# A change to a kernel

A Trainium2 kernel in Tile for eight cores. Each change is traced through the code before it is run; then its result is given, and at the end why.

## The reference

~~~python
import jax, jax.numpy as jnp
from jax import lax
import numpy as np
D_MODEL = 1024
BATCH = 1
SEQ = 2048
DEPTH = 1
GRID_W = 64
Q_BLOCK = 128
ROPE_THETA = 10000.0
EPS = 1e-6
D_MIX = D_MODEL
A_HEAD_DIM = 64
A_WIDTH = D_MIX // 2
A_HEADS = A_WIDTH // A_HEAD_DIM
A_KV_HEADS = 2
B_WIDTH = D_MIX - A_WIDTH
B_V_HEAD_DIM = 128
B_HEADS = B_WIDTH // B_V_HEAD_DIM
B_NOPE_DIM = 64
B_ROPE_DIM = 32
B_QK_DIM = B_NOPE_DIM + B_ROPE_DIM
B_Q_RANK = 384
B_KV_RANK = 256
_SIZES = (
    A_WIDTH,
    A_KV_HEADS * A_HEAD_DIM,
    A_KV_HEADS * A_HEAD_DIM,
    A_WIDTH,
    B_Q_RANK,
    B_KV_RANK,
    B_ROPE_DIM,
    B_WIDTH,
)
N_IN = int(sum(_SIZES))
_SPLITS = tuple(int(v) for v in np.cumsum(_SIZES)[:-1])
kernel_name = "hybrid_gqa_mla_parallel_groups"
def rms_norm(x, g):
    xf = x.astype(jnp.float32)
    y = xf * lax.rsqrt(jnp.mean(xf * xf, axis=-1, keepdims=True) + EPS)
    return (y * g.astype(jnp.float32)).astype(x.dtype)
def axial_rope_tables(seq_len, dim):
    rows = seq_len // GRID_W
    row = jnp.repeat(jnp.arange(rows, dtype=jnp.float32), GRID_W)
    col = jnp.tile(jnp.arange(GRID_W, dtype=jnp.float32), rows)
    half = dim // 2
    inv = 1.0 / (ROPE_THETA ** (jnp.arange(0, half, 2, dtype=jnp.float32) / half))
    ang_r = row[:, None] * inv[None, :]
    ang_c = col[:, None] * inv[None, :]
    return jnp.cos(ang_r), jnp.sin(ang_r), jnp.cos(ang_c), jnp.sin(ang_c)
def _rotate(xh, cos, sin):
    x1, x2 = jnp.split(xh, 2, axis=-1)
    return jnp.concatenate([x1 * cos - x2 * sin, x1 * sin + x2 * cos], axis=-1)
def apply_axial_rope(x, tables):
    cr, sr, cc, sc = tables
    xf = x.astype(jnp.float32)
    xr, xc = jnp.split(xf, 2, axis=-1)
    out = jnp.concatenate([_rotate(xr, cr, sr), _rotate(xc, cc, sc)], axis=-1)
    return out.astype(x.dtype)
def blocked_attention(q, k, v):
    bsz, n_heads, s_len, dk = q.shape
    n_kv = k.shape[1]
    grp = n_heads // n_kv
    dv = v.shape[-1]
    nb = s_len // Q_BLOCK
    scale = 1.0 / float(np.sqrt(dk))
    qb = q.reshape(bsz, n_kv, grp, nb, Q_BLOCK, dk).transpose(3, 0, 1, 2, 4, 5)
    def one_block(qblk):
        s = jnp.einsum('bkgqd,bksd->bkgqs', qblk, k).astype(jnp.float32) * scale
        p = jax.nn.softmax(s, axis=-1).astype(v.dtype)
        return jnp.einsum('bkgqs,bksd->bkgqd', p, v)
    out = lax.map(one_block, qb)
    out = out.transpose(1, 0, 4, 2, 3, 5)
    return out.reshape(bsz, s_len, n_heads * dv)
def setup_float32(seed: int = 0) -> dict:
    key = jax.random.key(0)
    ks = jax.random.split(key, 16)
    f32 = jnp.float32
    def w(k, shape, fan_in):
        return jax.random.normal(k, shape, f32) * (fan_in ** -0.5)
    def gain(k, shape):
        return 1.0 + 0.02 * jax.random.normal(k, shape, f32)
    return {
        "x": jax.random.normal(ks[0], (BATCH, SEQ, D_MODEL), f32),
        "norm_in": gain(ks[1], (DEPTH, D_MODEL)),
        "w_in": w(ks[2], (DEPTH, D_MODEL, N_IN), D_MODEL),
        "a_q_norm": gain(ks[3], (DEPTH, A_HEAD_DIM)),
        "a_k_norm": gain(ks[4], (DEPTH, A_HEAD_DIM)),
        "b_cq_norm": gain(ks[5], (DEPTH, B_Q_RANK)),
        "b_ckv_norm": gain(ks[6], (DEPTH, B_KV_RANK)),
        "w_uq": w(ks[7], (DEPTH, B_Q_RANK, B_HEADS * B_QK_DIM), B_Q_RANK),
        "w_ukv": w(ks[8], (DEPTH, B_KV_RANK, B_HEADS * (B_NOPE_DIM + B_V_HEAD_DIM)), B_KV_RANK),
        "b_q_norm": gain(ks[9], (DEPTH, B_QK_DIM)),
        "b_k_norm": gain(ks[10], (DEPTH, B_QK_DIM)),
        "w_out": w(ks[11], (DEPTH, D_MIX, D_MODEL), D_MIX),
    }
def reference_float32(x, norm_in, w_in, a_q_norm, a_k_norm, b_cq_norm, b_ckv_norm,
              w_uq, w_ukv, b_q_norm, b_k_norm, w_out):
    bsz, s_len, _ = x.shape
    rope_a = axial_rope_tables(s_len, A_HEAD_DIM)
    rope_b = axial_rope_tables(s_len, B_ROPE_DIM)
    h = x
    for l in range(DEPTH):
        xn = rms_norm(h, norm_in[l])
        proj = jnp.einsum('bsd,dn->bsn', xn, w_in[l])
        a_q, a_k, a_v, a_g, b_cq, b_ckv, b_kr, b_g = jnp.split(proj, _SPLITS, axis=-1)
        q = a_q.reshape(bsz, s_len, A_HEADS, A_HEAD_DIM).transpose(0, 2, 1, 3)
        k = a_k.reshape(bsz, s_len, A_KV_HEADS, A_HEAD_DIM).transpose(0, 2, 1, 3)
        v = a_v.reshape(bsz, s_len, A_KV_HEADS, A_HEAD_DIM).transpose(0, 2, 1, 3)
        q = apply_axial_rope(rms_norm(q, a_q_norm[l]), rope_a)
        k = apply_axial_rope(rms_norm(k, a_k_norm[l]), rope_a)
        y_a = blocked_attention(q, k, v)
        c_q = rms_norm(b_cq, b_cq_norm[l])
        c_kv = rms_norm(b_ckv, b_ckv_norm[l])
        qb = jnp.einsum('bsr,rn->bsn', c_q, w_uq[l]).reshape(bsz, s_len, B_HEADS, B_QK_DIM)
        kvb = jnp.einsum('bsr,rn->bsn', c_kv, w_ukv[l]).reshape(
            bsz, s_len, B_HEADS, B_NOPE_DIM + B_V_HEAD_DIM)
        k_nope, vb = jnp.split(kvb, [B_NOPE_DIM], axis=-1)
        k_rope = jnp.broadcast_to(b_kr[:, :, None, :], (bsz, s_len, B_HEADS, B_ROPE_DIM))
        kb = jnp.concatenate([k_nope, k_rope], axis=-1)
        qb = rms_norm(qb, b_q_norm[l]).transpose(0, 2, 1, 3)
        kb = rms_norm(kb, b_k_norm[l]).transpose(0, 2, 1, 3)
        qb = jnp.concatenate([qb[..., :B_NOPE_DIM],
                              apply_axial_rope(qb[..., B_NOPE_DIM:], rope_b)], axis=-1)
        kb = jnp.concatenate([kb[..., :B_NOPE_DIM],
                              apply_axial_rope(kb[..., B_NOPE_DIM:], rope_b)], axis=-1)
        vb = vb.transpose(0, 2, 1, 3)
        y_b = blocked_attention(qb, kb, vb)
        y = jnp.concatenate([y_a * jax.nn.silu(a_g), y_b * jax.nn.silu(b_g)], axis=-1)
        h = h + jnp.einsum('bsm,md->bsd', y, w_out[l])
    return h
_drawn_inputs = setup_float32
def setup_float32(seed=0):
    import zlib
    import numpy as np
    out = dict(_drawn_inputs(seed))
    spreads = {}
    factors = {'norm_in': 8.0,
     'a_q_norm': 8.0,
     'a_k_norm': 8.0,
     'b_cq_norm': 8.0,
     'b_ckv_norm': 8.0,
     'b_q_norm': 8.0,
     'b_k_norm': 8.0}
    for name, (base, spread) in spreads.items():
        noise = np.random.default_rng([zlib.crc32(name.encode()), seed]).standard_normal(out[name].shape)
        drawn = base * np.exp(spread * noise) if base else spread * noise
        out[name] = __import__('jax').numpy.asarray(drawn.astype(out[name].dtype))
    for name, factor in factors.items():
        out[name] = (out[name] * factor).astype(out[name].dtype)
    return out
def setup_inputs():
    return {k: jnp.asarray(v).astype(jnp.bfloat16) for k, v in setup_float32(0).items()}
def reference(**inputs):
    out = reference_float32(**{k: v.astype(jnp.float32) for k, v in inputs.items()})
    return jax.tree.map(lambda v: v.astype(jnp.bfloat16), out)
~~~

## The kernel

This version passes the check below.

~~~python
import numpy as np
import concourse.bass as bass
import concourse.tile as tile
from concourse import mybir
from concourse.libnrt import PhysicalAddress, get_dma_mask_from_physical, logical_to_physical_core_id
F32 = mybir.dt.float32
F16 = mybir.dt.float16
BF16 = mybir.dt.bfloat16
AF = mybir.ActivationFunctionType
ALU = mybir.AluOpType
AX = mybir.AxisListType
S = 2048
D = 1024
EPS = 1e-6
NH = 8
NB = 4
GRID_W = 64
VW = 2 * 65 + 4 * 129
def input_shard_spec():
    return {"x": (None, ("core_a", "core_b", "hbm"), None)}
def _rope_tables():
    def tab(dim):
        half = dim // 2
        inv = 1.0 / (10000.0 ** (np.arange(0, half, 2, dtype=np.float64) / half))
        tok = np.arange(S)
        row = (tok // GRID_W)[:, None] * inv[None, :]
        col = (tok % GRID_W)[:, None] * inv[None, :]
        c = np.concatenate([np.cos(row), np.cos(row), np.cos(col), np.cos(col)], 1)
        s = np.concatenate([-np.sin(row), np.sin(row), -np.sin(col), np.sin(col)], 1)
        return c, s
    ca, sa = tab(64)
    cb, sb = tab(32)
    t = np.concatenate([ca, sa, cb, sb], 1).astype(np.float32)
    return t.reshape(8, 2, 128, 192).transpose(0, 2, 1, 3).copy()
def kernel(tc, ins, outs):
    from contextlib import ExitStack
    with ExitStack() as es:
        _kernel(tc, ins, outs, es)
def _kernel(tc, ins, outs, es):
    nc = tc.nc
    groups = [list(range(8))]
    rope_d = nc.inline_tensor(_rope_tables().reshape(8 * 128, 384), name="rope_tab")
    id_d = nc.inline_tensor(np.eye(128, dtype=np.float16), name="ident16")
    import ml_dtypes
    idb_d = nc.inline_tensor(np.eye(128).astype(ml_dtypes.bfloat16), name="identb16")
    x, w_in, w_uq, w_ukv, w_out, out = ins["x"], ins["w_in"], ins["w_uq"], ins["w_ukv"], ins["w_out"], outs[0]
    cst = es.enter_context(tc.tile_pool(name="cst", bufs=1))
    wk = es.enter_context(tc.tile_pool(name="wk", bufs=2))
    ps = es.enter_context(tc.tile_pool(name="ps", bufs=1, space=bass.MemoryType.PSUM))
    PSB = {"s": 3, "p1": 2, "am": 3}
    def drop(tl):
        held_am.discard(slot_of[tl[:].name][1])
    held_am = set()
    def bank(tag, shape=(128, 512), dt=F32, hold=False):
        if tag == "am":
            i = min((k for k in range(3) if k not in held_am), key=lambda k: slots[tag][k])
            tl = ps.tile(list(shape), dt, name="bk_am", tag=f"am{i}", bufs=1)
            if hold:
                held_am.add(i)
        else:
            tl = ps.tile(list(shape), dt, name="bk_" + tag, tag=tag, bufs=PSB[tag])
            i = min(range(PSB[tag]), key=lambda k: slots[tag][k])
        nm = tl[:].name
        slots[tag][i] += 0.01
        last_use[nm] = slots[tag][i] + 0.06
        slot_of[nm] = (tag, i)
        return tl
    nc.scalar.preload_act_table_set("natural_log_exp_and_others")
    es.enter_context(tc.manual_schedule())
    free = {"pe": 0.6, "act": 0.2, "dve": 0.2, "pool": 0.5, "dma": 1.2}
    writes = {}
    last_use = {}
    stage_end = [0.0]
    def region(ap):
        pitch, n = ap.ap[0]
        off = ap.offset if isinstance(ap.offset, int) else 0
        ext = sum((c - 1) * abs(st) for st, c in ap.ap[1:]) + 1
        p0, f0 = off // pitch, off % pitch
        return p0, p0 + n, f0, f0 + ext
    def ready(ap):
        r, t = region(ap), 0.0
        for q, e in writes.get(ap.name, ()):
            if e > t and r[0] < q[1] and q[0] < r[1] and r[2] < q[3] and q[2] < r[3]:
                t = e
        return t
    def wrote(ap, e):
        w = writes.setdefault(ap.name, [])
        w.append((region(ap), e))
        if len(w) > 96:
            del w[0]
    def cols(ap):
        n = 1
        for d in ap.shape[1:]:
            n *= d
        return n
    class _Q:
        def __init__(self, eng, key):
            self._e, self._k = eng, key
        def __getattr__(self, nm):
            fn = getattr(self._e, nm)
            key = self._k
            def call(*args, **kw):
                aps = [v for v in list(args) + list(kw.values()) if isinstance(v, bass.AP)]
                outs_ = [aps[0]] + [kw[k] for k in ("accum_out",) if k in kw]
                ins_ = [v for v in aps if all(v is not o for o in outs_)]
                n = max(cols(v) for v in aps[:2])
                psum = any(v.name.startswith("bk_") for v in aps)
                wide = psum or any(v.dtype == F32 for v in aps)
                if key == "pe":
                    n = cols(kw["rhs"]) if "rhs" in kw else 128
                    d = 0.0
                elif key == "act":
                    d = 0.05 + n * 0.836e-3 + (0.093 if "accum_out" in kw else 0.0) + (0.135 if "bias" in kw and not isinstance(kw["bias"], float) else 0.0)
                elif key == "dve":
                    d = 0.068 + n * (1.042e-3 if wide else 0.522e-3)
                else:
                    d = 0.1 + n * (0.85e-3 if nm == "memset" else 2.1e-3)
                t = free[key]
                for v in ins_:
                    t = max(t, ready(v) + (0.07 if key == "pe" else 0.12))
                for v in outs_:
                    t = max(t, last_use.get(v.name, 0.0) if key == "pe" else 0.0)
                if key == "pe":
                    k = int((t - 0.6) / 3.41)
                    d = n * (0.513e-3 if tick.get(k - 1, 0) >= 3060 else 0.83e-3)
                    tick[k] = tick.get(k, 0) + n
                free[key] = e = t + d
                for v in outs_:
                    wrote(v, e)
                for v in aps:
                    if v.name in slot_of:
                        tag, i = slot_of[v.name]
                        slots[tag][i] = max(slots[tag][i], e)
                stage_end[0] = max(stage_end[0], e)
                return fn(*args, **kw)
            return call
    tick = {}
    slots = {k: [0.0] * v for k, v in PSB.items()}
    slot_of = {}
    V_, A_, P_, T_ = _Q(nc.vector, "dve"), _Q(nc.scalar, "act"), _Q(nc.gpsimd, "pool"), _Q(nc.tensor, "pe")
    SY_ = nc.sync
    def dma_in(dst, src, dur, after=-1.0):
        free["dma"] = max(free["dma"], after + 1.4) + dur
        wrote(dst, free["dma"] + 0.95)
        return SY_.dma_start(out=dst, in_=src)
    xb = cst.tile([128, 2, D], BF16, name="xb")
    gi = cst.tile([8, 128], BF16, name="gi")
    gm = cst.tile([5, 128], BF16, name="gm")
    ident = cst.tile([128, 128], F16, name="ident")
    identb = cst.tile([128, 128], BF16, name="identb")
    nc.scalar.dma_start(out=gi[:], in_=ins["norm_in"][0, :].rearrange("(j p) -> j p", p=128))
    nc.scalar.dma_start(out=identb[:], in_=idb_d[:, :])
    for t in range(2):
        dma_in(xb[:, t, :], x[0, t * 128:(t + 1) * 128, :], 0.8)
    W = cst.tile([128, 8, 2464], BF16, name="W")
    wv = w_in[0].rearrange("(j p) n -> p j n", p=128)
    def load_w(a, b, after=-1.0):
        for j in range(8):
            wrote(W[:, j, a:b], max(free["dma"], after + 1.4) + (b - a) * 0.0062 + 0.95)
        free["dma"] = max(free["dma"], after + 1.4) + (b - a) * 0.0062
        return nc.sync.dma_start(out=W[:, :, a:b], in_=wv[:, :, a:b])
    pid = nc.gpsimd.partition_id()
    rope = cst.tile([128, 2, 192], F32, name="rope")
    nc.gpsimd.dma_start(out=rope[:].rearrange("p t f -> p (t f)"), in_=rope_d[bass.ds(pid * 128, 128), :])
    nc.gpsimd.dma_start(out=gm[0:2, :], in_=ins["b_ckv_norm"][0, :].rearrange("(j p) -> j p", p=128))
    nc.gpsimd.dma_start(out=gm[2:5, :], in_=ins["b_cq_norm"][0, :].rearrange("(j p) -> j p", p=128))
    grow = cst.tile([1, 128], BF16, name="grow")
    growb = cst.tile([1, 192], BF16, name="growb")
    nc.scalar.dma_start(out=grow[:, 64:128], in_=ins["a_k_norm"][:, :])
    nc.scalar.dma_start(out=grow[:, 0:64], in_=ins["a_q_norm"][:, :])
    free["dma"] += 0.2
    load_w(512, 768)
    free["dma"] += 0.6
    load_w(0, 256)
    load_w(256, 512)
    nc.sync.dma_start(out=ident[:], in_=id_d[:, :])
    free["dma"] += 0.2
    nc.sync.dma_start(out=growb[:, 96:192], in_=ins["b_k_norm"][:, :])
    nc.sync.dma_start(out=growb[:, 0:96], in_=ins["b_q_norm"][:, :])
    load_w(1664, 1952)
    wukv = cst.tile([128, 2, 768], BF16, name="wukv")
    dma_in(wukv[:], w_ukv[0].rearrange("(j p) n -> p j n", p=128), 1.2)
    wuq = cst.tile([128, 3, 384], BF16, name="wuq")
    wo = cst.tile([128, 8, D], BF16, name="wo")
    KA = cst.tile([128, 8, 2, 256], F16, name="KA")
    KB = cst.tile([128, 8, 4, 256], F16, name="KB")
    VA = cst.tile([128, 8, 2, 130], BF16, name="VA")
    VB = cst.tile([128, 8, 2, 516], BF16, name="VB")
    kaS = cst.tile([64, 2, 256], F16, name="kaS")
    kbS = cst.tile([96, 4, 256], F16, name="kbS")
    vaS = cst.tile([128, 2, 130], BF16, name="vaS")
    vbS = cst.tile([128, 2, 516], BF16, name="vbS")
    QA = cst.tile([128, 8, 256], F16, name="QA")
    QB = cst.tile([128, 4, 256], F16, name="QB")
    SG = cst.tile([128, 2, D], F32, name="SG")
    ZA = [cst.tile([128, 2, 128], F16, name=f"ZA{i}") for i in range(2)]
    ZB = [cst.tile([128, 128], F16, name=f"ZB{i}") for i in range(2)]
    ones1 = cst.tile([1, 128], BF16, name="ones1")
    epsb = cst.tile([128, 1], F32, name="epsb")
    ONES = float(np.array([0x3C003C00], np.uint32).view(np.float32)[0])
    wz = cst.tile([128, 512], BF16, name="wz")
    V_.memset(wz[:].bitcast(F32), 0.0)
    V_.memset(epsb[:], EPS)
    def warm(n, c=512):
        pwz = bank("p1" if n > 4 else "am")
        for _ in range(n):
            T_.matmul(pwz[:, 0:c], lhsT=wz[:, 0:128], rhs=wz[:, 0:c], start=True, stop=True)
    warm(8)
    V_.memset(KA[64:128].rearrange("p a b c -> p (a b c)").bitcast(F32), ONES)
    V_.memset(ones1[:], 1.0)
    V_.memset(QA[64:128].rearrange("p a b -> p (a b)").bitcast(F32), 0.0)
    for t in range(2):
        V_.memset(vaS[:, t, :].rearrange("p (k c) -> p k c", c=65)[:, :, 64:65], -1.0)
        V_.memset(vbS[:, t, :].rearrange("p (k c) -> p k c", c=129)[:, :, 128:129], -1.0)
    def fill(ap, val):
        P_.memset(ap.bitcast(F32), val)
    cc_cm = tc.collective(replica_groups=groups, shared_outs=[KA[0:64], VA[:], VB[:], KB[0:96]], sems=4)
    cc = cc_cm.__enter__()
    sm = cc.sems
    def bcast(i, dst, src, pat):
        free["dma"] = max(free["dma"], ready(src) + 0.6) + (1.46, 1.48, 5.87, 4.37)[i]
        wrote(dst, free["dma"] + 0.35)
        return cc.remote_dma_broadcast_einops(dst, src, remote_sem=sm[i], repeat="R p f -> S p R f")
    xT = cst.tile([128, 2, 8, 128], F16, name="xT")
    gcol = cst.tile([128, 13], F32, name="gcol")
    gt = cst.tile([128, 320], F32, name="gt")
    pg = bank("s", (128, 8), BF16)
    ssx = cst.tile([128, 2], F32, name="ssx")
    rx = cst.tile([128, 2], F32, name="rx")
    lnx = cst.tile([128, 2], F32, name="lnx")
    rxs = {n: cst.tile([128, 2], F32, name=f"rx{n}") for n in (64, 256, 384)}
    nrx = cst.tile([128, 2], F32, name="nrx")
    pxt = [bank("am" if i < 3 else "s", (128, 4, 128), BF16) for i in range(4)]
    def sqx(t):
        junk = wk.tile([128, D], BF16, name="junk", tag="junk")
        A_.activation(junk[:], xb[:, t, :], AF.Square, accum_out=ssx[:, t:t + 1])
    sqx(0)
    sqx(1)
    T_.transpose(pg[:], gi[:], identb[0:8, 0:8])
    V_.tensor_copy(gcol[:, 0:8], pg[:])
    for i in range(4):
        t, j0 = i // 2, 4 * (i % 2)
        for j in range(4):
            T_.transpose(pxt[i][:, j, :], xb[:, t, (j0 + j) * 128:(j0 + j + 1) * 128], identb[:])
        if i != 1:
            V_.tensor_tensor(xT[:, t, j0:j0 + 4, :], pxt[i][:], gcol[:, j0:j0 + 4].unsqueeze(2).to_broadcast([128, 4, 128]), op=ALU.mult)
        else:
            for j in range(4):
                A_.activation(xT[:, 0, 4 + j, :], pxt[1][:, j, :], AF.Copy, scale=gcol[:, 4 + j:5 + j])
    T16 = cst.tile([128, 2, 4, 2, 96], F16, name="T16")
    def mk_tables(idx, goff, n, rdim, coff):
        no = n - rdim
        if no:
            P_.tensor_copy(T16[:, :, idx, 0, 0:no], gt[:, goff:goff + no].unsqueeze(1).to_broadcast([128, 2, no]))
        P_.tensor_tensor(T16[:, :, idx, 0, no:n], rope[:, :, coff:coff + rdim],
                         gt[:, goff + no:goff + n].unsqueeze(1).to_broadcast([128, 2, rdim]), op=ALU.mult)
        c = rdim // 4
        for a in range(2):
            for b in range(2):
                o = (2 * a + b) * c
                so = goff + no + (2 * a + 1 - b) * c
                P_.tensor_tensor(T16[:, :, idx, 1, no + o:no + o + c], rope[:, :, coff + rdim + o:coff + rdim + o + c],
                                 gt[:, so:so + c].unsqueeze(1).to_broadcast([128, 2, c]), op=ALU.mult)
    A_.activation(lnx[:], ssx[:], AF.Ln, bias=epsb[:], scale=1.0 / D)
    A_.activation(rx[:], lnx[:], AF.Exp, scale=-0.5)
    for n in (64, 256, 384):
        V_.tensor_scalar_mul(rxs[n][:], rx[:], float(1.0 / np.sqrt(n)))
    V_.tensor_scalar_mul(lnx[:], lnx[:], -0.5)
    V_.tensor_scalar_mul(nrx[:], rx[:], -1.0)
    def proj(ap, t, a, b):
        for j in range(8):
            T_.matmul(ap, lhsT=xT[:, t, j, :], rhs=W[:, j, a:b], start=(j == 0), stop=(j == 7), skip_group_check=True)
    def proj_g(ap, t, a, b):
        for j in range(8):
            T_.matmul(ap, lhsT=xT[:, t, j, :], rhs=W[:, j, a:b], start=(j == 0), stop=(j == 7), skip_group_check=True)
            if j % 2:
                yield "h"
    def rstd(ss, n, tag):
        r = wk.tile([128, n], F32, name="rstd", tag=tag)
        A_.activation(r[:], ss, AF.Ln, bias=epsb[:])
        A_.activation(r[:], r[:], AF.Exp, scale=-0.5)
        return r
    def norm_rope(src, H, Dh, rdim, idx, t, o, rr, fast=False, sb=False, sqt=None, done=None):
        no = Dh - rdim
        hs = None if sb else "h"
        sq = wk.tile([128, H, Dh], F32, name="sq", tag="sq")[:] if sqt is None else sqt.rearrange("p (h d) -> p h d", h=H)
        A_.activation(sq, src, AF.Square, scale=rxs[64][:, t:t + 1] if rr else float(Dh ** -0.5))
        yield hs, 1.2
        ss = wk.tile([128, H], F32, name="ss", tag="ss")
        V_.tensor_reduce(ss[:], sq, axis=AX.X, op=ALU.add)
        yield hs, 1.4
        r = wk.tile([128, H], F32, name="rq", tag="rq")
        A_.activation(r[:], ss[:], AF.Ln, bias=epsb[:])
        if rr:
            A_.activation(r[:], r[:], AF.Exp, scale=-0.5, bias=lnx[:, t:t + 1])
        else:
            A_.activation(r[:], r[:], AF.Exp, scale=-0.5)
        yield hs, 1.2
        E_ = V_ if fast else P_
        qn = wk.tile([128, H, Dh], F16, name="qn", tag="qn")
        (P_ if sb else V_).tensor_tensor(qn[:], src, r[:].unsqueeze(2).to_broadcast([128, H, Dh]), op=ALU.mult)
        if done is not None:
            done()
        yield None, (0.3 if sb else 1.0)
        E_.tensor_tensor(o, qn[:], T16[:, t, idx, 0, 0:Dh].unsqueeze(1).to_broadcast([128, H, Dh]), op=ALU.mult)
        t2 = wk.tile([128, H, rdim], F16, name="t2", tag="t2")
        t2v = t2[:].rearrange("p h (a b c) -> p h a b c", a=2, b=2)
        qv = qn[:, :, no:Dh].rearrange("p h (a b c) -> p h a b c", a=2, b=2)
        Ts = T16[:, t, idx, 1, no:Dh].rearrange("p (a b c) -> p a b c", a=2, b=2)
        for b in range(2):
            E_.tensor_tensor(t2v[:, :, :, b, :], qv[:, :, :, 1 - b, :], Ts[:, :, b, :].unsqueeze(1).to_broadcast([128, H, 2, rdim // 4]), op=ALU.mult)
        E_.tensor_tensor(o[:, :, no:Dh], o[:, :, no:Dh], t2[:], op=ALU.add)
        yield None, (1.3 if fast else 3.2)
    def run(g):
        for _ in g:
            pass
    def qa_half(t, g, src, fast=False):
        qo = wk.tile([128, 4, 64], F16, name="qo", tag="qo")
        yield from norm_rope(src.rearrange("p (h d) -> p h d", h=4), 4, 64, 64, 0, t, qo[:], True, fast, not fast)
        pt = bank("am", (64, 4, 128), F16)
        for h in range(4):
            T_.transpose(pt[:, h, :], qo[:, h, :], ident[:])
        if fast:
            V_.tensor_copy(QA[0:64, 4 * g:4 * g + 4, t * 128:(t + 1) * 128], pt[:])
        else:
            A_.copy(QA[0:64, 4 * g:4 * g + 4, t * 128:(t + 1) * 128], pt[:])
        yield None
    pA = bank("s", (128, 2, 256))
    for t in range(2):
        proj(pA[:, t, :], t, 512, 768)
    pg2 = bank("s", (128, 128))
    T_.matmul(pg2[:], lhsT=ones1[:], rhs=grow[:], start=True, stop=True)
    pqa = bank("p1", (128, 256))
    proj(pqa[:], 0, 0, 256)
    kv4 = pA[:].rearrange("p t (h d) -> p t h d", d=64)
    sqk = wk.tile([128, 2, 2, 64], F32, name="sqk", tag="sqk")
    for t in range(2):
        A_.activation(sqk[:, t], kv4[:, t, 0:2, :], AF.Square, scale=rxs[64][:, t:t + 1])
    A_.copy(gt[:, 64:128], pg2[:, 64:128])
    A_.activation(gt[:, 0:64], pg2[:, 0:64], AF.Copy, scale=0.125)
    mk_tables(1, 64, 64, 64, 0)
    mk_tables(0, 0, 64, 64, 0)
    gq0 = qa_half(0, 0, pqa[:], True)
    next(gq0)
    ssk = wk.tile([128, 2, 2], F32, name="ssk", tag="ssk")
    V_.tensor_reduce(ssk[:], sqk[:], axis=AX.X, op=ALU.add)
    next(gq0)
    rk = wk.tile([128, 4], F32, name="rk", tag="rk")
    A_.activation(rk[:], ssk[:].rearrange("p t h -> p (t h)"), AF.Ln, bias=epsb[:])
    for t in range(2):
        A_.activation(rk[:, 2 * t:2 * t + 2], rk[:, 2 * t:2 * t + 2], AF.Exp, scale=-0.5, bias=lnx[:, t:t + 1])
    next(gq0)
    pqb = bank("p1", (128, 256))
    proj(pqb[:], 0, 256, 512)
    kn = wk.tile([128, 2, 2, 64], F16, name="kn", tag="kn")
    V_.tensor_tensor(kn[:], kv4[:, :, 0:2, :], rk[:].rearrange("p (t h) -> p t h", t=2).unsqueeze(3).to_broadcast([128, 2, 2, 64]), op=ALU.mult)
    for t in range(2):
        A_.activation(vaS[:, t, :].rearrange("p (k c) -> p k c", c=65)[:, :, 0:64], kv4[:, t, 2:4, :], AF.Copy, scale=rx[:, t:t + 1])
    q0s = cst.tile([128, 256], F32, name="q0s")
    A_.copy(q0s[:], pqb[:])
    ko = wk.tile([128, 2, 2, 64], F16, name="ko", tag="ko")
    kt2 = wk.tile([128, 2, 2, 64], F16, name="kt2", tag="kt2")
    V_.tensor_tensor(ko[:], kn[:], T16[:, :, 1, 0, 0:64].unsqueeze(2).to_broadcast([128, 2, 2, 64]), op=ALU.mult)
    for a in range(2):
        for b in range(2):
            o, so = (2 * a + b) * 16, (2 * a + 1 - b) * 16
            V_.tensor_tensor(kt2[:, :, :, o:o + 16], kn[:, :, :, so:so + 16],
                             T16[:, :, 1, 1, o:o + 16].unsqueeze(2).to_broadcast([128, 2, 2, 16]), op=ALU.mult)
    V_.tensor_tensor(ko[:], ko[:], kt2[:], op=ALU.add)
    next(gq0)
    next(gq0)
    warm(2)
    ptk = bank("am", (64, 2, 256), F16)
    for t in range(2):
        for h in range(2):
            T_.transpose(ptk[:, h, t * 128:(t + 1) * 128], ko[:, t, h, :], ident[:])
    ka_last = A_.copy(kaS[:], ptk[:])
    pL = [bank("s", (128, 288)) for t in range(2)]
    proj(pL[0][:], 0, 1664, 1952)
    run(gq0)
    proj(pL[1][:], 1, 1664, 1952)
    n0 = bcast(0, KA[0:64].rearrange("p r k t -> p r (k t)"), kaS[:].rearrange("p k t -> p (k t)"), None)
    n1 = bcast(1, VA[:].rearrange("p r t f -> p r (t f)"), vaS[:].rearrange("p t f -> p (t f)"), None)
    DEP = mybir.DependencyInfo(mybir.DependencyClass.Sync, mybir.DependencyReason.DATA)
    i1 = load_w(1280, 1664)
    i2 = dma_in(wuq[:], w_uq[0].rearrange("(j p) n -> p j n", p=128), 0.9)
    i3 = load_w(768, 1280)
    for ii in (i1, i2, i3):
        tc.add_manual_dep(ii.ins, ka_last.ins.name, DEP, reason="loads behind the exchange")
    for z in ZA:
        fill(z[:].rearrange("p a b -> p (a b)"), 0.0)
    ssc = cst.tile([128, 2], F32, name="ssc")
    kr = cst.tile([128, 2, 32], F32, name="kr")
    sskr = cst.tile([128, 2], F32, name="sskr")
    rc = wk.tile([128, 2], F32, name="rc", tag="rc")
    cn = cst.tile([128, 2, 256], F16, name="cn")
    cT = cst.tile([128, 2, 2, 128], F16, name="cT")
    sq4 = cst.tile([128, 2, 4, 64], F32, name="sq4")
    knr = cst.tile([128, 2, 4, 64], F32, name="knr")
    krr = cst.tile([128, 2, 32], F32, name="krr")
    kr2 = cst.tile([128, 2, 32], F32, name="kr2")
    ss4 = cst.tile([128, 2, 4], F32, name="ss4")
    kb = cst.tile([128, 2, 4, 96], F16, name="kb")
    knn = cst.tile([128, 2, 4, 64], F16, name="knn")
    for t in range(2):
        sqc = wk.tile([128, 256], BF16, name="sqc", tag="junk")
        A_.activation(sqc[:], pL[t][:, 0:256], AF.Square, scale=rxs[256][:, t:t + 1], accum_out=ssc[:, t:t + 1])
    A_.activation(rc[:], ssc[:], AF.Ln, bias=epsb[:])
    for t in range(2):
        A_.activation(rc[:, t:t + 1], rc[:, t:t + 1], AF.Exp, scale=-0.5, bias=lnx[:, t:t + 1])
    pg2b = bank("am", (128, 192))
    pg3 = bank("s", (128, 5), BF16)
    T_.matmul(pg2b[:], lhsT=ones1[:], rhs=growb[:], start=True, stop=True)
    T_.transpose(pg3[:], gm[:], identb[0:5, 0:5])
    for t in range(2):
        A_.activation(cn[:, t, :], pL[t][:, 0:256], AF.Copy, scale=rc[:, t:t + 1])
    A_.copy(gcol[:, 8:13], pg3[:])
    A_.activation(gt[:, 128:224], pg2b[:, 0:96], AF.Copy, scale=float(1.0 / np.sqrt(96.0)))
    A_.copy(gt[:, 224:320], pg2b[:, 96:192])
    for t in range(2):
        A_.activation(kr[:, t, :], pL[t][:, 256:288], AF.Copy, scale=rx[:, t:t + 1])
    mk_tables(3, 224, 96, 32, 128)
    def lat():
        ptc = bank("am", (128, 2, 2, 128), F16)
        for t in range(2):
            for j in range(2):
                T_.transpose(ptc[:, t, j, :], cn[:, t, j * 128:(j + 1) * 128], ident[:])
        for j in range(2):
            A_.activation(cT[:, :, j, :], ptc[:, :, j, :], AF.Copy, scale=gcol[:, 8 + j:9 + j])
        yield None, 1.0
        for t in range(2):
            for i in range(2):
                pu = bank("am", (128, 384))
                for j in range(2):
                    T_.matmul(pu[:], lhsT=cT[:, t, j, :], rhs=wukv[:, j, i * 384:(i + 1) * 384], start=(j == 0), stop=(j == 1))
                puv = pu[:].rearrange("p (h d) -> p h d", h=2)
                A_.activation(sq4[:, t, 2 * i:2 * i + 2, :], puv[:, :, 0:64], AF.Square, scale=float(96.0 ** -0.5))
                vb_last = A_.copy(vbS[:, t, 258 * i:258 * (i + 1)].rearrange("p (k c) -> p k c", c=129)[:, :, 0:128], puv[:, :, 64:192])
                A_.copy(knr[:, t, 2 * i:2 * i + 2, :], puv[:, :, 0:64])
                yield None, 0
        i2 = load_w(1952, 2464)
        tc.add_manual_dep(i2.ins, vb_last.ins.name, DEP, reason="load behind the exchange")
        for t in range(2):
            sq3 = wk.tile([128, 32], F32, name="sq3", tag="sq3")
            A_.activation(sq3[:], kr[:, t, :], AF.Square, scale=float(96.0 ** -0.5), accum_out=sskr[:, t:t + 1])
        n2 = bcast(2, VB[:].rearrange("p r t f -> p r (t f)"), vbS[:].rearrange("p t f -> p (t f)"), None)
        P_.tensor_tensor(krr[:], kr[:], T16[:, :, 3, 0, 64:96], op=ALU.mult)
        for a in range(2):
            for b in range(2):
                o, so = (2 * a + b) * 8, (2 * a + 1 - b) * 8
                P_.tensor_tensor(kr2[:, :, o:o + 8], kr[:, :, so:so + 8], T16[:, :, 3, 1, 64 + o:64 + o + 8], op=ALU.mult)
        P_.tensor_tensor(krr[:], krr[:], kr2[:], op=ALU.add)
        fill(QB[96:128].rearrange("p a b -> p (a b)"), 0.0)
        mk_tables(2, 128, 96, 32, 128)
        yield "d", 0
        V_.tensor_reduce(ss4[:], sq4[:], axis=AX.X, op=ALU.add)
        V_.tensor_tensor(ss4[:], ss4[:], sskr[:].unsqueeze(2).to_broadcast([128, 2, 4]), op=ALU.add)
        yield None, 1.2
        r4 = rstd(ss4[:].rearrange("p t h -> p (t h)"), 8, "r4")
        r4v = r4[:].rearrange("p (t h) -> p t h", t=2)
        yield None, 0.9
        V_.tensor_tensor(knn[:], knr[:], r4v.unsqueeze(3).to_broadcast([128, 2, 4, 64]), op=ALU.mult)
        P_.tensor_tensor(kb[:, :, :, 64:96], krr[:].unsqueeze(2).to_broadcast([128, 2, 4, 32]), r4v.unsqueeze(3).to_broadcast([128, 2, 4, 32]), op=ALU.mult)
        V_.tensor_tensor(kb[:, :, :, 0:64], knn[:], T16[:, :, 3, 0, 0:64].unsqueeze(2).to_broadcast([128, 2, 4, 64]), op=ALU.mult)
        fill(KB[96:128].rearrange("p a b c -> p (a b c)"), ONES)
        yield None, 1.6
        for t in range(2):
            pt3 = bank("am", (96, 4, 128), F16)
            for h in range(4):
                T_.transpose(pt3[:, h, :], kb[:, t, h, :], ident[:])
            kb_last = A_.copy(kbS[:, :, t * 128:(t + 1) * 128], pt3[:])
            yield None, 0
        n3 = bcast(3, KB[0:96].rearrange("p r k t -> p r (k t)"), kbS[:].rearrange("p k t -> p (k t)"), None)
        i3 = dma_in(wo[:], w_out[0].rearrange("(j p) n -> p j n", p=128), 6.4)
        for ii in (i3,):
            tc.add_manual_dep(ii.ins, kb_last.ins.name, DEP, reason="loads behind the exchange")
        cc.wait_inc(sm[2], n2, acquire=[VB[:]])
        cc.wait_inc(sm[3], n3, acquire=[KB[0:96]])
        cc_cm.__exit__(None, None, None)
        yield None
    cc.wait_inc(sm[0], n0, acquire=[KA[0:64]])
    cc.wait_inc(sm[1], n1, acquire=[VA[:]])
    y = {}
    sscq = cst.tile([128, 2], F32, name="sscq")
    def cq_path(t, fast=False):
        pc = bank("am", (128, 384), hold=True)
        yield from proj_g(pc[:], t, 1280, 1664)
        A_.activation(wk.tile([128, 384], BF16, name="sqcq", tag="junk")[:], pc[:], AF.Square, scale=rxs[384][:, t:t + 1],
                      accum_out=sscq[:, t:t + 1])
        r = wk.tile([128, 1], F32, name="rcq", tag="rcq")
        A_.activation(r[:], sscq[:, t:t + 1], AF.Ln, bias=epsb[:])
        A_.activation(r[:], r[:], AF.Exp, scale=-0.5, bias=lnx[:, t:t + 1])
        cqn = wk.tile([128, 384], F16, name="cqn", tag="cqn")
        A_.activation(cqn[:], pc[:], AF.Copy, scale=r[:, 0:1])
        drop(pc)
        yield None, 2.2
        pt2 = bank("am", (128, 3, 128), F16)
        for j in range(3):
            T_.transpose(pt2[:, j, :], cqn[:, j * 128:(j + 1) * 128], ident[:])
        cqT = wk.tile([128, 3, 128], F16, name="cqT", tag="cqT")
        for j in range(3):
            A_.activation(cqT[:, j, :], pt2[:, j, :], AF.Copy, scale=gcol[:, 10 + j:11 + j])
        yield "a", 1.1
        pu = bank("am", (128, 384), hold=True)
        for j in range(3):
            T_.matmul(pu[:], lhsT=cqT[:, j, :], rhs=wuq[:, j, :], start=(j == 0), stop=(j == 2))
        yield "h"
        qo = wk.tile([128, 4, 96], F16, name="qbo", tag="qbo")
        yield from norm_rope(pu[:].rearrange("p (h d) -> p h d", h=4), 4, 96, 32, 2, t, qo[:], False, fast, done=lambda: drop(pu))
        pt = bank("am", (96, 4, 128), F16)
        for h in range(4):
            T_.transpose(pt[:, h, :], qo[:, h, :], ident[:])
        A_.copy(QB[0:96, :, t * 128:(t + 1) * 128], pt[:])
        yield "a"
    def gate(t, i):
        pgt = bank("am", hold=True)
        yield from proj_g(pgt[:], t, 768 if i == 0 else 1952, 1280 if i == 0 else 2464)
        gs = wk.tile([128, 512], F32, name="gs", tag="gs", bufs=3)
        yield "h", 0.3
        V_.tensor_scalar(gs[:], pgt[:], nrx[:, t:t + 1], 80.0, op0=ALU.mult, op1=ALU.min)
        drop(pgt)
        yield None, 1.8
        e = wk.tile([128, 512], F32, name="ge", tag="ge")
        A_.activation(e[:], gs[:], AF.Exp)
        yield None
        A_.activation(e[:], e[:], AF.Ln, bias=1.0)
        yield None
        A_.activation(e[:], e[:], AF.Exp, scale=-1.0)
        P_.tensor_tensor(SG[:, t, i * 512:(i + 1) * 512], gs[:], e[:], op=ALU.mult)
        yield None
    units = []
    for t in range(2):
        units += [("A", t, g) for g in range(4)] + [("B", t, h) for h in range(4)]
    mx = {}
    def p1_seq():
        for u, (kind, t, g) in enumerate(units):
            for uu, nm in ((2, "q0b"), (4, "kb"), (4, "cq0"), (8, "qa1"), (12, "cq1")):
                if u == uu:
                    need(nm)
            H = 2 if kind == "A" else 1
            mx[u] = wk.tile([128, H, 4], F32, name="mx", tag="mx" + kind)
            for h in range(H):
                for c in range(4):
                    pb = bank("p1")
                    if kind == "A":
                        T_.matmul(pb[:], lhsT=QA[:, 2 * g + h, t * 128:(t + 1) * 128], rhs=KA[:, 2 * c:2 * c + 2, g // 2, :], start=True, stop=True)
                    else:
                        T_.matmul(pb[:], lhsT=QB[:, g, t * 128:(t + 1) * 128], rhs=KB[:, 2 * c:2 * c + 2, g, :], start=True, stop=True)
                    V_.tensor_reduce(mx[u][:, h, c:c + 1], pb[:], axis=AX.X, op=ALU.max)
                    if h == H - 1 and c == 3:
                        z = (ZA if kind == "A" else ZB)[u % 2]
                        if kind == "A":
                            V_.tensor_reduce(z[:, :, 64:65].rearrange("p h o -> p (h o)"), mx[u][:], axis=AX.X, op=ALU.max, negate=True)
                        else:
                            V_.tensor_reduce(z[:, 96:97], mx[u][:, 0, :], axis=AX.X, op=ALU.max, negate=True)
                    yield u
            pend.append([u, free["dve"] + 0.1])
    pend = []
    done = set()
    def p1_fin(u):
        kind, t, g = units[u]
        pm = bank("am")
        z = (ZA if kind == "A" else ZB)[u % 2]
        if kind == "A":
            for h in range(2):
                T_.matmul(pm[:, h * 128:(h + 1) * 128], lhsT=z[:, h, :], rhs=ident[:], start=True, stop=True)
            A_.copy(QA[64:65, 2 * g:2 * g + 2, t * 128:(t + 1) * 128], pm[64:65, 0:256].rearrange("p (h q) -> p h q", h=2))
        else:
            T_.matmul(pm[:, 0:128], lhsT=z[:], rhs=ident[:], start=True, stop=True)
            A_.copy(QB[96:97, g, t * 128:(t + 1) * 128], pm[96:97, 0:128])
        done.add(u)
    gen = p1_seq()
    p1_over = [False]
    pulls = [0]
    ends, tot = [], 0
    for kind, t, g in units:
        tot += 8 if kind == "A" else 4
        ends.append(tot)
    wants = {ends[1]: ("q0b",), ends[3]: ("kb", "cq0"), ends[7]: ("qa1",), ends[11]: ("cq1",)}
    def fin_z(now=False):
        if pend and (now or p1_over[0] or pend[0][1] <= free["pe"]):
            p1_fin(pend.pop(0)[0])
    def pull():
        if not p1_over[0]:
            try:
                next(gen)
                pulls[0] += 1
            except StopIteration:
                p1_over[0] = True
    def p1_stall():
        return min(slots["p1"]) - free["pe"]
    def may_pull(n):
        if p1_over[0]:
            return False
        if pulls[0] in ends and any(e[0] in wants.get(pulls[0], ()) for e in jobs):
            return False
        if pulls[0] > n + 8 + 6:
            return False
        return p1_stall() < 0.15
    def must_pull(n):
        m = min(n + 3, len(steps) - 1)
        return not p1_over[0] and pulls[0] < ends[steps[m][0]]
    def S_(u, j):
        kind, t, g = units[u]
        sp = bank("s")
        P = wk.tile([128, 4, 128], BF16, name="P", tag="P", bufs=4)
        if kind == "A":
            for tt in range(2):
                T_.matmul(sp[:, tt * 256:(tt + 1) * 256], lhsT=KA[:, j, g // 2, tt * 128:(tt + 1) * 128], rhs=QA[:, 2 * g:2 * g + 2, t * 128:(t + 1) * 128], start=True, stop=True)
        else:
            for i in range(4):
                r, tt = (j * 4 + i) // 2, i % 2
                T_.matmul(sp[:, i * 128:(i + 1) * 128], lhsT=KB[:, r, g, tt * 128:(tt + 1) * 128], rhs=QB[:, g, t * 128:(t + 1) * 128], start=True, stop=True)
        A_.activation(P[:].rearrange("p h q -> p (h q)"), sp[:], AF.Exp)
        return P
    accs = {}
    yn = cst.tile([128, D], F32, name="yn")
    def PV(u, j, P):
        kind, t, g = units[u]
        if j == 0:
            accs[u] = bank("am", hold=True)
        acc = accs[u]
        for i in range(4):
            if kind == "A":
                tt, h = i // 2, i % 2
                T_.matmul(acc[:, h * 65:(h + 1) * 65], lhsT=P[:, i, :], rhs=VA[:, j, tt, (g // 2) * 65:(g // 2 + 1) * 65],
                          start=(j == 0 and i == 0), stop=(j == 7 and tt == 1), skip_group_check=True)
            else:
                kt = j * 4 + i
                T_.matmul(acc[:, 0:129], lhsT=P[:, i, :], rhs=VB[:, kt // 2, kt % 2, g * 129:(g + 1) * 129],
                          start=(kt == 0), stop=(kt == 15), skip_group_check=True)
    def fin_unit(u):
        kind, t, g = units[u]
        acc = accs[u]
        if t:
            need(f"g{t}{0 if kind == 'A' else 1}")
        if t not in y:
            y[t] = cst.tile([128, D], BF16, name=f"y{t}")
        rcp = wk.tile([128, 4], F32, name="rcp", tag="rcp")
        if kind == "A":
            av = acc[:, 0:130].rearrange("p (h c) -> p h c", c=65)
            V_.reciprocal(rcp[:, 0:2], av[:, :, 64])
            o = g * 128
            yt = wk.tile([128, 2, 64], F32, name="yt", tag="yt") if t else yn[:, o:o + 128].rearrange("p (h d) -> p h d", h=2)
            V_.tensor_tensor(yt[:] if t else yt, av[:, :, 0:64], rcp[:, 0:2].unsqueeze(2).to_broadcast([128, 2, 64]), op=ALU.mult)
            if t:
              P_.tensor_tensor(y[t][:, o:o + 128], yt[:].rearrange("p h d -> p (h d)"), SG[:, t, o:o + 128], op=ALU.mult)
        else:
            V_.reciprocal(rcp[:, 0:1], acc[:, 128:129])
            o = 512 + g * 128
            if t == 0:
              V_.tensor_scalar_mul(yn[:, o:o + 128], acc[:, 0:128], rcp[:, 0:1])
            else:
              V_.scalar_tensor_tensor(y[t][:, o:o + 128], acc[:, 0:128], rcp[:, 0:1], SG[:, t, o:o + 128], op0=ALU.mult, op1=ALU.mult)
    fin0 = fin_unit
    def fin_unit(u):
        fin0(u)
        drop(accs[u])
    yT = {}
    def y_tr(t, j0, j1):
        if t not in yT:
            yT[t] = cst.tile([128, 8, 128], BF16, name=f"yT{t}")
        pt = bank("am", (128, j1 - j0, 128), BF16)
        for j in range(j0, j1):
            T_.transpose(pt[:, j - j0, :], y[t][:, j * 128:(j + 1) * 128], identb[:])
        A_.copy(yT[t][:, j0:j1, :], pt[:])
    obs = {}
    def o_add(t, i, po):
        if t not in obs:
            obs[t] = cst.tile([128, D], BF16, name=f"ob{t}")
        V_.tensor_tensor(obs[t][:, i * 512:(i + 1) * 512], po[:], xb[:, t, i * 512:(i + 1) * 512], op=ALU.add)
    def exchange(t):
        OB = W[:, :, t * D:(t + 1) * D]
        ov = out[0].rearrange("(r t p) f -> p r t f", r=8, t=2)
        with tc.collective(replica_groups=groups, shared_outs=[OB], sems=2) as c2:
            ns = []
            for i in range(2):
                ns.append(c2.remote_dma_broadcast_einops(OB[:, :, i * 512:(i + 1) * 512], obs[t][:, i * 512:(i + 1) * 512], remote_sem=c2.sems[i], repeat="R p f -> S p R f"))
            for i in range(2):
                c2.wait_inc(c2.sems[i], ns[i], acquire=[OB[:, :, i * 512:(i + 1) * 512]])
                for q in range(2):
                    nc.sync.dma_start(out=ov[:, 4 * q:4 * q + 4, t, i * 512:(i + 1) * 512], in_=OB[:, 4 * q:4 * q + 4, i * 512:(i + 1) * 512])
    fin_cc = []
    def open_last():
        cm = tc.collective(replica_groups=groups, shared_outs=[W[:, :, D:2 * D]], sems=2)
        fin_cc.append((cm, cm.__enter__()))
    def last_exchange():
        OB = W[:, :, D:2 * D]
        cm, c2 = fin_cc[0]
        ov = out[0].rearrange("(r t p) f -> p r t f", r=8, t=2)
        for arm in tc.SwitchCoreId([mybir.EngineType.Pool, mybir.EngineType.SP]):
            me = arm.logical % 8
            phys = [logical_to_physical_core_id(arm.logical - me + r, arm.node_id_4) for r in range(8)]
            masks = [get_dma_mask_from_physical(phys[r], phys[0]) for r in range(8)]
            if me == 0:
                c2.wait_entry_barrier(synchronizes=[OB])
                total = sum(bin(m).count("1") for m in masks[1:])
                for i in range(2):
                    sl = slice(i * 512, (i + 1) * 512)
                    nc.sync.dma_start(out=ov[:, 0, 1, sl], in_=obs[1][:, sl])
                for i in range(2):
                    sl = slice(i * 512, (i + 1) * 512)
                    c2.wait_inc(c2.sems[i], total, acquire=[OB[:, 1:8, sl]])
                    nc.sync.dma_start(out=ov[:, 1:4, 1, sl], in_=OB[:, 1:4, sl])
                    nc.sync.dma_start(out=ov[:, 4:8, 1, sl], in_=OB[:, 4:8, sl])
            else:
                dst = PhysicalAddress.from_phys(phys[0], node_id=arm.node_id_4)
                for i in range(2):
                    sl = slice(i * 512, (i + 1) * 512)
                    c2.remote_dma(OB[:, me, sl], obs[1][:, sl], remote_sem=c2.sems[i], pid=dst.pnc, routing_id=dst.rid, dma_engine_mask=masks[me])
        cm.__exit__(None, None, None)
    def out0():
        need("g00")
        need("g01")
        for i in range(4):
            P_.tensor_tensor(y[0][:, i * 256:(i + 1) * 256], yn[:, i * 256:(i + 1) * 256], SG[:, 0, i * 256:(i + 1) * 256], op=ALU.mult)
            yield None
        yield None, 2.0
        y_tr(0, 0, 4)
        yield None
        y_tr(0, 4, 8)
        yield "a", 1.2
        for i in range(2):
            po = bank("am", hold=True)
            for j in range(8):
                T_.matmul(po[:], lhsT=yT[0][:, j, :], rhs=wo[:, j, i * 512:(i + 1) * 512], start=(j == 0), stop=(j == 7))
                if j % 2:
                    yield "h"
            o_add(0, i, po)
            drop(po)
            yield "a"
        exchange(0)
        yield
        yield
        open_last()
        yield
    def q1_job():
        pq = bank("am", hold=True)
        yield from proj_g(pq[:], 1, 0, 512)
        q1s = SG[:, 1, 0:512]
        y[1] = cst.tile([128, D], BF16, name="y1")
        A_.copy(q1s, pq[:])
        drop(pq)
        yield "d", 0.3
        qo = y[1][:, 0:512].bitcast(F16).rearrange("p (h d) -> p h d", h=8)
        yield from norm_rope(q1s.rearrange("p (h d) -> p h d", h=8), 8, 64, 64, 0, 1, qo, True, False, True, SG[:, 1, 512:1024])
        yield None, 2.4
        for g in range(2):
            pt = bank("am", (64, 4, 128), F16)
            for h in range(4):
                T_.transpose(pt[:, h, :], qo[:, 4 * g + h, :], ident[:])
            A_.copy(QA[0:64, 4 * g:4 * g + 4, 128:256], pt[:])
            yield None, 0
    jobs = [("q0b", qa_half(0, 1, q0s[:])), ("kb", lat()), ("cq0", cq_path(0, True)), ("g00", gate(0, 0)), ("g01", gate(0, 1)), ("qa1", q1_job()),
            ("cq1", cq_path(1)), ("g10", gate(1, 0)), ("g11", gate(1, 1))]
    state = {nm: (None if nm in ("kb", "q0b") else "a") for nm, _ in jobs}
    turn = [0]
    due = {}
    first = {"kb": ("", cn[:, 1, :]), "q0b": ("", q0s[:]), "cq0": ("", W[:, 7, 1280:1664]), "g00": ("", W[:, 7, 768:1280]), "g10": ("", W[:, 7, 768:1280]),
             "g01": ("kb", W[:, 7, 1952:2464]), "g11": ("kb", W[:, 7, 1952:2464])}
    def step_job(e):
        stage_end[0] = 0.0
        try:
            r = next(e[1])
            state[e[0]] = r[0] if isinstance(r, tuple) else r
            due[e[0]] = 0.0 if isinstance(r, tuple) and r[1] == 0 else stage_end[0] + 0.1
        except StopIteration:
            state[e[0]] = None
            jobs.remove(e)
    def work():
        held = any(state.get(e[0]) == "h" for e in jobs)
        now = free["pe"] if done else max(free["pe"], min(slots["p1"]))
        for e in jobs[:4]:
            if e[0] not in due and e[0] in first:
                if any(f[0] == first[e[0]][0] for f in jobs):
                    continue
                due[e[0]] = ready(first[e[0]][1])
            if state.get(e[0]) == "d" and 0 not in done:
                continue
            if state.get(e[0]) != "h" and min(slots["am"][k] for k in range(3) if k not in held_am) > now + 0.1:
                continue
            if not (held and state.get(e[0]) == "a") and due.get(e[0], 0.0) <= now + 0.1:
                step_job(e)
                return True
        return False
    def need(name):
        if any(e[0] == name for e in jobs):
            for e in list(jobs):
                while e in jobs and state.get(e[0]) == "h":
                    step_job(e)
            for e in list(jobs):
                while e in jobs and e[0] == name:
                    step_job(e)
    for z in ZB:
        fill(z[:], 0.0)
    steps = [(u, j) for u, (kind, t, g) in enumerate(units) for j in range(8 if kind == "A" else 4)]
    while 0 not in done:
        if pend:
            while pend[0][1] > free["pe"] and work():
                pass
            fin_z(True)
        elif min(slots["p1"]) > free["pe"] + 0.1 and work():
            pass
        else:
            pull()
    LAG = 2
    Ps = {}
    po1 = [None, None]
    tail, tail2 = [], []
    def out1(js):
        for j in js:
            for i in range(2):
                if po1[i] is None:
                    po1[i] = bank("p1")
                    T_.matmul(po1[i][:], lhsT=identb[:], rhs=xb[:, 1, i * 512:(i + 1) * 512], start=True, stop=False, skip_group_check=True)
                T_.matmul(po1[i][:], lhsT=yT[1][:, j, :], rhs=wo[:, j, i * 512:(i + 1) * 512], start=False, stop=(j == 7), skip_group_check=True)
    for n in range(len(steps) + LAG):
        if n < len(steps):
            u, j = steps[n]
            while u not in done:
                if pend:
                    fin_z(True)
                else:
                    pull()
            Ps[n] = S_(u, j)
            fin_z()
            np_, nw = 0, 0
            while True:
                if np_ < 2 and may_pull(n):
                    pull()
                    np_ += 1
                elif nw < 3 and work():
                    nw += 1
                else:
                    break
            if np_ == 0 and (must_pull(n) or pulls[0] < n + 9):
                pull()
        else:
            work()
        if n >= LAG:
            u, j = steps[n - LAG]
            PV(u, j, Ps.pop(n - LAG))
            kind, t, g = units[u]
            if j == (7 if kind == "A" else 3):
                fin_unit(u)
                if u == 7:
                    jobs.append(("out0", out0()))
                    state["out0"] = None
                if t == 1:
                    tail.append((g, g + 1, n) if kind == "A" else (4 + g, 5 + g, n))
        if p1_over[0] and n < len(steps):
            if tail2 and n >= tail2[0][2] + 2:
                a, b, m = tail2.pop(0)
                out1(range(a, b))
            if tail and n >= tail[0][2] + 2:
                a, b, m = tail.pop(0)
                y_tr(1, a, b)
                tail2.append((a, b, n))
    while tail:
        a, b, m = tail.pop(0)
        y_tr(1, a, b)
        tail2.append((a, b, 0))
    for a, b, m in tail2:
        out1(range(a, b))
    obs[1] = cst.tile([128, D], BF16, name="ob1")
    for i in range(2):
        A_.copy(obs[1][:, i * 512:i * 512 + 288], po1[i][:, 0:288])
        V_.tensor_copy(obs[1][:, i * 512 + 288:(i + 1) * 512], po1[i][:, 288:512])
    last_exchange()
~~~

## The check

Each version is built for the chip and then run in the instruction-level simulator with its race detector on. The run must end, and the outputs must be finite and agree with the reference within bounds. A version can fail by a data race, a semaphore race, a deadlock, NaN or inf, wrong values, a read of memory that it has not written, or a refusal by the build. The simulator fills memory that was never written with NaN and refuses most reads of bytes that still belong to an earlier tile. Tile gives a tile its slot at its first write; tiles of one tag take their slots in the order in which the code first writes them, while other ready work may be reordered; a deadlock over slots is found when the kernel is built.

## Change 1, to the kernel above

~~~diff
--- before.py
+++ after.py
@@ -751,8 +751,8 @@
                 T_.transpose(pt[:, h, :], qo[:, 4 * g + h, :], ident[:])
             A_.copy(QA[0:64, 4 * g:4 * g + 4, 128:256], pt[:])
             yield None, 0
-    jobs = [("q0b", qa_half(0, 1, q0s[:])), ("kb", lat()), ("cq0", cq_path(0, True)), ("g00", gate(0, 0)), ("g01", gate(0, 1)), ("qa1", q1_job()),
-            ("cq1", cq_path(1)), ("g10", gate(1, 0)), ("g11", gate(1, 1))]
+    jobs = [("q0b", qa_half(0, 1, q0s[:])), ("kb", lat()), ("cq0", cq_path(0, True)), ("g00", gate(0, 0)), ("g01", gate(0, 1)), ("g10", gate(1, 0)), ("qa1", q1_job()),
+            ("cq1", cq_path(1)), ("g11", gate(1, 1))]
     state = {nm: (None if nm in ("kb", "q0b") else "a") for nm, _ in jobs}
     turn = [0]
     due = {}
~~~

### Trace

1. The diff has one hunk, the `jobs` list. `("g10", gate(1, 0))` moves from behind `cq1` to in front of `qa1`. The new order is q0b, kb, cq0, g00, g01, g10, qa1, cq1, g11. It touches the trace order of g10's users: an "am" bank, tags "gs" (3 slots) and "ge" (2 slots), and `SG[:, 1, 0:512]`. No shape, size or semaphore changes.

2. Who else uses `SG[:, 1, 0:512]`? In `q1_job`: `q1s = SG[:, 1, 0:512]`, then `A_.copy(q1s, pq[:])`. So qa1 parks the raw query projection there, and `norm_rope` reads it twice: `A_.activation(sq, src, AF.Square, ...)` and, since `sb` is True, `P_.tensor_tensor(qn[:], src, ...)`. The squares go to `SG[:, 1, 512:1024]`, which belongs to g11.

3. What does g10 write? With t=1, i=0 its last line is `P_.tensor_tensor(SG[:, t, i * 512:(i + 1) * 512], gs[:], e[:], op=ALU.mult)`, that is `SG[:, 1, 0:512]`. The readers are `fin_unit` for units 8 to 11: `P_.tensor_tensor(y[t][:, o:o + 128], ..., SG[:, t, o:o + 128], ...)`, behind `need("g10")`. The bytes therefore need this order: q1s write, qn read, g10 write, `fin_unit` read.

4. Does anything besides list position impose that? `first["g10"]` is `("", W[:, 7, 768:1280])`, a wait for weights alone. `gate` contains no `need("qa1")`. `need("qa1")` sits in `p1_seq` at u=8 and `need("g10")` in `fin_unit` at t=1. Neither tests the other job. The list order was the guard.

5. Which is stepped first now? `work()` walks `jobs[:4]` and steps the first eligible entry. g10 enters the window after two removals, qa1 after three. Both begin in state "a", so neither starts while another job is "h". When both are eligible g10 wins. During its four projection yields and the next `yield "h", 0.3`, g10 is "h" and qa1 cannot start.

6. Can qa1 overtake afterwards? After `drop(pgt)` g10 has three activation stages left, the last with the SG multiply. Each becomes due at `stage_end[0] + 0.1`, and g10 is tried before qa1 on every call. qa1 meanwhile needs four projection yields, the copy, a "d" yield, square, reduce, and Ln/Exp before the qn read. So g10's multiply is traced before the q1s copy, or at the latest between copy and qn read.

7. Could `need("qa1")` force qa1 first? `ends[7]` is 4*8 + 4*4 = 48. `may_pull` refuses at 48 pulls while qa1 is pending; the fallback `pulls[0] < n + 9` (or `must_pull`) then pulls, from about n = 40. `need` finishes held jobs and then qa1 alone. If g10 had not started by then, qa1 would run first and the values would survive. Before n = 40 there are some forty trips with up to three `work()` calls each, besides the calls before unit 0 is done, against roughly fifty job stages ahead. The modelled clock decides this and is not summed here, but the margin favours g10 having run. This escape stays a residual possibility.

8. What results when g10 goes first? `A_.copy(q1s, pq[:])` overwrites the finished gate with raw projections. `need("g10")` finds the job removed and returns. Units 8 to 11 multiply attention by x-projected queries in place of the negated silu value. In the other interleaving, qn is made from gate values with the query's norm. Both are finite and wrong for the second token tile's A half, which `out1` carries into every output column.

9. Is it a race instead? Both orders are traced through one SG tile, and Tile adds semaphores for WAW and WAR between ScalarE and GpSimd in traced order. The accesses are ordered, only in the wrong sense, so no race is reported.

10. Slots: `held_am` is filled and emptied within g10, and starts in state "a" are refused while a job is "h". Tags "gs" and "ge" have their readers within the same gate, so a cycle is unlikely, though the stages of different gates interleave. All SG bytes read have been written, so no NaN from unwritten memory. `y[1]` is still made in `q1_job` before unit 8.

11. Forecast: the leading fault is the clobbered gate (or clobbered queries) in `SG[:, 1, 0:512]`, giving finite wrong values. It fails to occur only if the scheduler delays g10 until `need("qa1")` has forced qa1 through.

Verdict before the run: it gives wrong values (chance of passing: 14 in 100).

### Result

The version gave wrong values.

~~~text
AssertionError: relative error 6.981509e-01 > 2e-2
assert 0.6981509391470424 < 0.02
~~~

## Trying a fix

Steps 5, 6 and 8 found this: with `g10` listed before `qa1`, both write `SG[:, 1, 0:512]` in the wrong order, which accounts for the error 0.698 against 0.02. The repair must finish `qa1` before either gate of `t` 1 writes SG, since `g11` overwrites the squares' scratch.

~~~diff
--- before.py
+++ after.py
@@ -527,4 +527,6 @@
         yield None
         A_.activation(e[:], e[:], AF.Exp, scale=-1.0)
+        if t:
+            need("qa1")
         P_.tensor_tensor(SG[:, t, i * 512:(i + 1) * 512], gs[:], e[:], op=ALU.mult)
         yield None
~~~

Projection and activations of `g10` stay ahead of `qa1`; only its SG multiply waits, so gate values follow the last scratch read. The calling gate is in state None, so `need` cannot re-enter it, and `q1_job` calls no `need`. At worst `acc`, `pu` and `pq` fill the three "am" banks, and `pq` is dropped before the transposes. The residual risk is `qn` or "am" slot pressure from the moved trace. No SBUF space is added. Chance of passing: 86 in 100.

The patched version passed the check.

The run confirms that finishing `qa1` before the SG multiply restores the values; the patched version was not run on a chip. The patch cures the fault and keeps `g10` listed ahead of `qa1`. The try's "At worst `acc`, `pu` and `pq`" is too high a bound: `pu` is held only in state "h", and `need` steps a held job out of that state, past `drop(pu)`, before it starts `qa1` and takes `pq`. The patch orders more than it must: `need("qa1")` traces all remaining stages of `qa1`, transposes included, at once, though only the `qn` read has to precede the multiply of `g10`. Its guard for `g11` was not tested alone.

## Why change 1 failed

The rule comes from the code: a slice of `SG` lent as scratch may take its gate only after the borrower's last read. No test in either job kept that order. In the passing kernel qa1 stood ahead of g10, so `work()` tried it first and it entered `jobs[:4]` earlier.

A chip would give wrong values too (not run): Tile's semaphores enforce the traced order, which is itself the wrong one.

The trace in hindsight. The forecast was right by the right cause; steps 2 to 4 decided it. Step 7, "roughly fifty job stages ahead", holds for g10's start: q0b 7, kb 13, cq0 14, g00 10 and g01 10 make 54, and g10's multiply comes in its ninth call, which makes 63. Step 7, "`need` finishes held jobs", is loose: it steps them only until they leave state "h", so a g10 started but not yet at its multiply would also have let the values survive. Step 6, "or at the latest between copy and qn read", is a guess: stages start by `due`, a modelled clock never summed, so list order alone does not prove it. The result settles step 7's doubt, since with `need("qa1")` forcing qa1 through first the values would have survived. It does not choose between the two interleavings of step 8, and neither does the passing run of the patched version, whose guard excludes both. Step 8, "with the query's norm", holds only if the gate lands after the `Square` read; before it, the norm too would come from gate values. Step 7's 48 pulls and n = 40 hold too.

To carry over. When jobs in a scheduling list are reordered, look up every buffer each moved job writes and check whether another job borrows the same slice as scratch. Tile orders the accesses as traced but does not know which value a later reader needs.
